# A change to a kernel

A Trainium2 kernel in raw Bass for eight cores. Each change is traced through the code before it is run; then its result is given, and at the end why.

## The reference

~~~python
import math
import jax, jax.numpy as jnp
from jax import lax
import numpy as np
D_MODEL = 2048
BATCH = 8
SEQ = 2048
DEPTH = 1
HEAD_DIM = 64
MIX_WIDTH = D_MODEL
DIFF_WIDTH = MIX_WIDTH // 2
DIFF_HEADS = DIFF_WIDTH // (2 * HEAD_DIM)
SWA_WIDTH = MIX_WIDTH - DIFF_WIDTH
SWA_Q_HEADS = SWA_WIDTH // HEAD_DIM
SWA_KV_HEADS = SWA_Q_HEADS // 4
SWA_GROUP = SWA_Q_HEADS // SWA_KV_HEADS
WINDOW = 128
Q_BLOCK = 128
D_FF = -(-8 * D_MODEL // (3 * 256)) * 256
RMS_EPS = 1e-5
DIFF_Q_COLS = DIFF_HEADS * 2 * HEAD_DIM
DIFF_K_COLS = DIFF_HEADS * 2 * HEAD_DIM
DIFF_V_COLS = DIFF_HEADS * 2 * HEAD_DIM
SWA_Q_COLS = SWA_Q_HEADS * HEAD_DIM
SWA_K_COLS = SWA_KV_HEADS * HEAD_DIM
SWA_V_COLS = SWA_KV_HEADS * HEAD_DIM
IN_COLS = DIFF_Q_COLS + DIFF_K_COLS + DIFF_V_COLS + SWA_Q_COLS + SWA_K_COLS + SWA_V_COLS
def alibi_slopes(n_heads):
    return np.array([2.0 ** (-8.0 * (h + 1) / n_heads) for h in range(n_heads)], dtype=np.float32)
def lambda_init_fn(layer_idx):
    return 0.8 - 0.6 * math.exp(-0.3 * layer_idx)
def rmsnorm(x, w):
    xf = x.astype(jnp.float32)
    y = xf * lax.rsqrt(jnp.mean(xf * xf, axis=-1, keepdims=True) + RMS_EPS)
    return (y * w.astype(jnp.float32)).astype(x.dtype)
def diff_attention(q, k, v, lq1, lk1, lq2, lk2, subln_w, lambda_init):
    B, S = q.shape[0], q.shape[1]
    nblk = S // Q_BLOCK
    lam = (jnp.exp(jnp.sum(lq1.astype(jnp.float32) * lk1.astype(jnp.float32)))
           - jnp.exp(jnp.sum(lq2.astype(jnp.float32) * lk2.astype(jnp.float32)))
           + lambda_init)
    slopes = jnp.asarray(alibi_slopes(DIFF_HEADS))
    scale = HEAD_DIM ** -0.5
    kpos = jnp.arange(S)
    qb = q.reshape(B, nblk, Q_BLOCK, DIFF_HEADS, 2, HEAD_DIM).transpose(1, 0, 2, 3, 4, 5)
    def one_block(args):
        qblk, n = args
        qpos = n * Q_BLOCK + jnp.arange(Q_BLOCK)
        s = jnp.einsum('bqhcd,bkhcd->bhcqk', qblk, k).astype(jnp.float32) * scale
        dist = (qpos[:, None] - kpos[None, :]).astype(jnp.float32)
        s = s - slopes[None, :, None, None, None] * dist
        s = jnp.where(dist >= 0, s, -jnp.inf)
        p = jax.nn.softmax(s, axis=-1)
        a = p[:, :, 0] - lam * p[:, :, 1]
        return jnp.einsum('bhqk,bkhe->bqhe', a.astype(v.dtype), v)
    o = lax.map(one_block, (qb, jnp.arange(nblk)))
    o = o.transpose(1, 0, 2, 3, 4).reshape(B, S, DIFF_HEADS, 2 * HEAD_DIM)
    o = rmsnorm(o, subln_w) * (1.0 - lambda_init)
    return o.reshape(B, S, DIFF_HEADS * 2 * HEAD_DIM)
def swa_sink_attention(q, k, v, sinks):
    B, S = q.shape[0], q.shape[1]
    nblk = S // WINDOW
    scale = HEAD_DIM ** -0.5
    qb = q.reshape(B, nblk, WINDOW, SWA_KV_HEADS, SWA_GROUP, HEAD_DIM)
    def band(t):
        tp = jnp.pad(t, ((0, 0), (WINDOW, 0), (0, 0), (0, 0)))
        tb = tp.reshape(B, nblk + 1, WINDOW, SWA_KV_HEADS, HEAD_DIM)
        return jnp.concatenate([tb[:, :-1], tb[:, 1:]], axis=2)
    kb, vb = band(k), band(v)
    s = jnp.einsum('bnqhgd,bnkhd->bnhgqk', qb, kb).astype(jnp.float32) * scale
    i = jnp.arange(WINDOW)[:, None]
    j = jnp.arange(2 * WINDOW)[None, :]
    dist = WINDOW + i - j
    blk = jnp.arange(nblk)[:, None, None]
    valid = (dist >= 0) & (dist < WINDOW) & (blk * WINDOW - WINDOW + j >= 0)
    slopes = jnp.asarray(alibi_slopes(SWA_Q_HEADS)).reshape(SWA_KV_HEADS, SWA_GROUP)
    s = s - slopes[:, :, None, None] * dist.astype(jnp.float32)
    s = jnp.where(valid[None, :, None, None], s, -jnp.inf)
    sink = jnp.broadcast_to(
        sinks.astype(jnp.float32).reshape(SWA_KV_HEADS, SWA_GROUP)[None, None, :, :, None, None],
        s.shape[:-1] + (1,))
    p = jax.nn.softmax(jnp.concatenate([s, sink], axis=-1), axis=-1)[..., :-1]
    o = jnp.einsum('bnhgqk,bnkhd->bnqhgd', p.astype(v.dtype), vb)
    return o.reshape(B, S, SWA_Q_HEADS * HEAD_DIM)
def setup_inputs(seed: int = 0) -> dict:
    key = jax.random.key(seed)
    ks = jax.random.split(key, 16)
    f32 = jnp.float32
    nrm = lambda k, shape, s: jax.random.normal(k, shape, f32) * s
    return {
        "x": nrm(ks[0], (BATCH, SEQ, D_MODEL), 1.0),
        "attn_norm_w": 1.0 + nrm(ks[1], (DEPTH, D_MODEL), 0.02),
        "w_in": nrm(ks[2], (DEPTH, D_MODEL, IN_COLS), D_MODEL ** -0.5),
        "lambda_q1": nrm(ks[3], (DEPTH, HEAD_DIM), 0.1),
        "lambda_k1": nrm(ks[4], (DEPTH, HEAD_DIM), 0.1),
        "lambda_q2": nrm(ks[5], (DEPTH, HEAD_DIM), 0.1),
        "lambda_k2": nrm(ks[6], (DEPTH, HEAD_DIM), 0.1),
        "subln_w": 1.0 + nrm(ks[7], (DEPTH, 2 * HEAD_DIM), 0.02),
        "sinks": nrm(ks[8], (DEPTH, SWA_Q_HEADS), 0.5),
        "w_out": nrm(ks[9], (DEPTH, MIX_WIDTH, D_MODEL), MIX_WIDTH ** -0.5),
        "ffn_norm_w": 1.0 + nrm(ks[10], (DEPTH, D_MODEL), 0.02),
        "w_gate": nrm(ks[11], (DEPTH, D_MODEL, D_FF), D_MODEL ** -0.5),
        "w_up": nrm(ks[12], (DEPTH, D_MODEL, D_FF), D_MODEL ** -0.5),
        "w_down": nrm(ks[13], (DEPTH, D_FF, D_MODEL), D_FF ** -0.5),
        "final_norm_w": 1.0 + nrm(ks[14], (D_MODEL,), 0.02),
    }
def reference(x, attn_norm_w, w_in, lambda_q1, lambda_k1, lambda_q2, lambda_k2, subln_w,
              sinks, w_out, ffn_norm_w, w_gate, w_up, w_down, final_norm_w):
    B, S = x.shape[0], x.shape[1]
    splits = np.cumsum([DIFF_Q_COLS, DIFF_K_COLS, DIFF_V_COLS, SWA_Q_COLS, SWA_K_COLS]).tolist()
    for l in range(DEPTH):
        lambda_init = lambda_init_fn(l)
        h = rmsnorm(x, attn_norm_w[l])
        proj = jnp.einsum('bsd,dc->bsc', h, w_in[l])
        qa, ka, va, qs, ksw, vs = jnp.split(proj, splits, axis=-1)
        oa = diff_attention(
            qa.reshape(B, S, DIFF_HEADS, 2, HEAD_DIM),
            ka.reshape(B, S, DIFF_HEADS, 2, HEAD_DIM),
            va.reshape(B, S, DIFF_HEADS, 2 * HEAD_DIM),
            lambda_q1[l], lambda_k1[l], lambda_q2[l], lambda_k2[l], subln_w[l], lambda_init)
        ob = swa_sink_attention(
            qs.reshape(B, S, SWA_Q_HEADS, HEAD_DIM),
            ksw.reshape(B, S, SWA_KV_HEADS, HEAD_DIM),
            vs.reshape(B, S, SWA_KV_HEADS, HEAD_DIM),
            sinks[l])
        mixed = jnp.concatenate([oa, ob], axis=-1)
        x = x + jnp.einsum('bsc,cd->bsd', mixed, w_out[l])
        h = rmsnorm(x, ffn_norm_w[l])
        g = jnp.einsum('bsd,df->bsf', h, w_gate[l])
        u = jnp.einsum('bsd,df->bsf', h, w_up[l])
        x = x + jnp.einsum('bsf,fd->bsd', jax.nn.silu(g) * u, w_down[l])
    return rmsnorm(x, final_norm_w)
~~~

## The kernel

This version passes the check below. Parts that the changes do not touch are left out, as marked.

~~~python
import math
from dataclasses import dataclass, field
import numpy as np
import concourse.bass as bass
import concourse.mybir as mybir
from concourse.bass_utils import run_bass_kernel_spmd
F32 = mybir.dt.float32
BF16 = mybir.dt.bfloat16
AF = mybir.ActivationFunctionType
ALU = mybir.AluOpType
AX = mybir.AxisListType
S = 2048
D = 2048
NK = 16
GT = 512
EPS = 1e-5
LAMBDA_INIT = 0.8 - 0.6 * math.exp(-0.3 * 0)
SLOPE_D = [2.0 ** (-8.0 * (h + 1) / 8) for h in range(8)]
SLOPE_S = [2.0 ** (-8.0 * (h + 1) / 16) for h in range(16)]
NSLOT = 5
NOBF = 2
XAHEAD = 4
NPT = 4
LAG = 3
THIRDS = [(0, 15), (15, 30), (30, 44)]
SPANS = [(t, 0, GT) for _ in range(2) for t in range(4)] + [(0, 0, GT), (1, 0, GT), (2, 0, GT),
                                                           (3, 0, 256), (3, 256, 384), (3, 384, GT)]
NSPAN = len(SPANS)
UNITS = ([("d", h) for h in range(7, 1, -1)] + [("w", c, i) for c in range(2) for i in range(4)]
         + [("d", 1), ("d", 0)])
KBUF = [0, 1, 0, 1, 0, 1] + [0] * 4 + [1] * 4 + [0, 1]
VBUF = [0, 0, 1, 1, 0, 0] + [1] * 8 + [0, 0]
VSET = {4: 2, 6: 4, 14: 3}
def heads_of(u):
    return [u[1], u[1]] if u[0] == "d" else [8 * u[1] + u[2], 8 * u[1] + 4 + u[2]]
def chunk_of(u):
    return u[1] if u[0] == "d" else 8 + 4 * u[1] + u[2]
def qk_columns():
    cols = [np.arange(128) + h * 128 for h in range(8)]
    cols += [np.arange(128) + 1024 + h * 128 for h in range(8)]
    for c in range(2):
        for i in range(4):
            a, b = 8 * c + i, 8 * c + 4 + i
            cols.append(np.concatenate([np.arange(64) + 3072 + a * 64, np.arange(64) + 3072 + b * 64]))
    cols += [np.arange(128) + 4096 + c * 128 for c in range(2)]
    return cols
def v_columns():
    cols = [np.concatenate([np.arange(128) + 2048 + h * 128 for h in (a, a - 1)]) for a in (7, 5, 3, 1)]
    return cols + [np.arange(256) + 4352]
def out_rows():
    rows = [np.arange(1024)]
    for c in range(2):
        for i in range(4):
            for hd in (8 * c + i, 8 * c + 4 + i):
                rows.append(1024 + hd * 64 + np.arange(64))
    return np.concatenate(rows)
@dataclass
class Dense:
# ... lines 59 to 64 left out
    cost: float = 1.0
    first: bool = False
    k0: int = 0
    bank: int = 0
    cols: tuple = (0, GT)
    sid: int = -1
    seq: int = 0
@dataclass
class Item:
    job: int
    mms: list
    exps: list
    blocks: list
    masks: list
    first: bool = False
    last: bool = False
BIAS_G = [(h, dd) for h in range(7, 1, -1) for dd in range(-3, 13)]
BIAS_D = [(0, h, d) for h in (1, 0) for d in range(5)] + [(1, h, d) for h in range(16) for d in range(2)]
BIAS_AT = {("g",) + b: n for n, b in enumerate(BIAS_G)}
BIAS_AT.update({b: len(BIAS_G) + n for n, b in enumerate(BIAS_D)})
NBIAS = len(BIAS_AT)
def far(h, d):
    return d > 0 and SLOPE_D[h] * (128 * (d - 1) + 1) > 124.0
def items_of(u, g, job):
    T0 = 4 * g
    out = []
    if u[0] == "d" and u[1] >= 2:
        h = u[1]
        for kt in range(T0):
            nq = sum(not far(h, T0 + j - kt) for j in range(4))
            if nq:
                b = BIAS_AT["g", h, T0 - kt]
                out.append(Item(job, [(kt, 0, nq, 0)], [(0, nq * 128, (b, b))],
                                [(kt, q, q * 128) for q in range(nq)], []))
        b = [BIAS_AT["g", h, -j] for j in range(4)]
        out.append(Item(job, [(T0, 0, 4, 0)], [(0, 512, (b[0], b[0]))],
                        [(T0, q, q * 128) for q in range(4)], [(0, 1, "C")]))
        out.append(Item(job, [(T0 + 1, 1, 3, 0), (T0 + 3, 3, 1, 384)],
# ... lines 103 to 121 left out
class Plan:
    def __init__(self):
        self.steps = []
        self.groups = []
        self.items = []
        self.jobs = []
# ... lines 128 to 132 left out
        self.banks = list(range(8))
# ... lines 134 to 137 left out
    def step(self, *s):
        self.steps.append(s)
    def bank(self):
        b = self.banks[self.turn % len(self.banks)]
        self.turn += 1
        return b
    def piece(self, *p):
        self.pieces.append(p)
        self.piece_last.append(-1)
        r = len(self.pieces) - 1
        slot = r if r <= NSLOT else (r - 1) % NSLOT
        self.slot.append(slot)
        self.slot_turn.append(self.slot[:r].count(slot) + 1)
        return r
    def follower(self, r):
        return None if r == NSLOT else r + NSLOT + (1 if r < NSLOT else 0)
    def begin(self, grp):
        n = len(self.groups)
        self.groups.append(grp)
        grp.bank = self.bank()
        grp.first = any(self.piece_last[r] < 0 for r in grp.pieces)
        kind = {"o": "x2", "d": "x2"}.get(grp.kind, grp.kind)
        self.empty[kind] += 1
        grp.seq = self.empty[kind]
        for r in grp.pieces:
            self.piece_last[r] = n
        return n
    def projections(self, units):
        out = []
        for n in units:
            u = UNITS[n]
            first_of_c = u[0] == "w" and u[2] == 0
            qrow = u[1] if u[0] == "d" else 16 + 4 * u[1] + u[2]
            r = self.piece("wi", qrow)
            out += [Dense("q", qrow, tg, [r], n) for tg in range(4)]
            if u[0] == "d" or first_of_c:
                krow = 8 + u[1] if u[0] == "d" else 24 + u[1]
                r = self.piece("wi", krow)
                out += [Dense("k", krow, tg, [r], n) for tg in range(4)]
            if n in VSET:
                rs = [self.piece("wv", VSET[n], half) for half in range(2)]
                out += [Dense("v", VSET[n], tt, rs, n, count=32, cost=0.5) for tt in range(8)]
        return out
    def whole(self, grp, empty=True):
        n = self.begin(grp)
        self.step("mm", n, 0, grp.count)
        if empty:
            self.step("ev", n)
        self.release(n)
        return n
    def release(self, n):
        for r in self.groups[n].pieces:
            if r in self.final and self.final[r] == id(self.groups[n]):
                if self.follower(r) is not None:
                    self.step("ld", self.follower(r))
    def stretch(self, groups):
        assert not self.rest
        self.rest = groups
        for grp in groups:
            for r in grp.pieces:
                self.final[r] = id(grp)
    def fill(self, cost):
        self.owed += cost
        while self.rest and self.owed >= 0.5:
            grp = self.rest[0]
            if self.done == 0:
                self.current = self.begin(grp)
            k = min(grp.count - self.done, max(1, int(self.owed / grp.cost + 0.5)))
            self.step("mm", self.current, self.done, self.done + k)
            self.owed -= k * grp.cost
            self.done += k
            if self.done == grp.count:
                self.rest.pop(0)
                self.done = 0
                self.step("ev", self.current)
                self.release(self.current)
                self.after_group()
    def after_group(self):
        for f in self.hooks:
            f()
    def flush(self):
        self.fill(1e6)
        self.owed = 0.0
    def run_jobs(self, jobs, reserve):
        lists = []
        for (n, g) in jobs:
            j = len(self.jobs)
            its = items_of(UNITS[n], g, j)
            first = len(self.items) + sum(len(x) for x in lists)
            lists.append(its)
            self.jobs.append((n, g, first, first + len(its) - 1))
        total = sum(len(x) for x in lists)
        work = sum((grp.count - (self.done if i == 0 else 0)) * grp.cost for i, grp in enumerate(self.rest))
        each = max(0.0, work - reserve * len(jobs)) / total
        boundary = min(reserve, work / len(jobs))
        for its in lists:
            for it in its:
                self.items.append(it)
                i = len(self.items) - 1
                self.step("qk", i)
                if i >= 1 and self.items[i - 1].masks:
                    self.step("mk", i - 1)
                self.fill(each / 2)
                self.later()
                if i >= LAG:
                    self.pv(i - LAG, boundary)
                self.fill(each / 2)
                self.rest_of_output()
    def pv(self, i, boundary):
        if self.items[i].first:
            self.fill(boundary)
        self.step("pv", i)
        if self.items[i].last:
            j = self.items[i].job
            self.step("f1", j)
            self.half_done.append(j)
            self.due.append([1, j])
    def rest_of_output(self):
        while self.half_done:
            self.step("f1b", self.half_done.pop(0))
    def later(self):
        for d in list(self.due):
            d[0] -= 1
            if d[0] < 0:
                self.due.remove(d)
                self.step("f2", d[1])
                self.step("tr", d[1])
    def drain(self, last_masks=True):
        n = len(self.items)
        if self.items[n - 1].masks:
            self.step("mk", n - 1)
        for i in range(n - LAG, n):
            self.fill(3)
            self.later()
            self.pv(i, 6)
            self.fill(3)
            self.rest_of_output()
        for _ in range(3):
            self.fill(3)
            self.later()
    def build(self):
        self.final = {}
        self.owed = 0.0
        self.due = []
        self.hooks = []
        self.half_done = []
        self.opening()
        self.banks, self.turn = [0, 1], 0
        nu = len(UNITS)
        for s in range(nu - 2):
            self.stretch(self.projections([s + 1]))
            self.run_jobs([(s, g) for g in range(4)], 12 if UNITS[s][0] == "d" else 6)
            self.flush()
        p = self.projections([nu - 1])
        self.stretch([p[4 * (i % 2) + i // 2] for i in range(8)])
        kept = self.rest[-2:]
        self.rest = self.rest[:-2]
        self.run_jobs([(nu - 2, g) for g in range(4)] + [(nu - 1, 0), (nu - 1, 1)], 6)
        self.flush()
        self.rest = kept
        self.run_jobs([(nu - 1, 2)], 12)
        self.flush()
        self.outproj_a(nu)
        self.outproj_b()
        self.ffn(0)
        self.ffn(1)
    def opening(self):
        q, k = self.piece("wi", UNITS[0][1]), self.piece("wi", 8 + UNITS[0][1])
        v = [[self.piece("wv", a, half) for half in range(2)] for a in range(2)]
        for r in range(NSLOT + 1):
            self.step("ld", r)
        waiting = []
        for tg in range(4):
            gq, gk = Dense("q", UNITS[0][1], tg, [q]), Dense("k", 8 + UNITS[0][1], tg, [k])
            gv = [Dense("v", a, 2 * tg + i, v[a], 2 * a, count=32, cost=0.5) for a in range(2) for i in range(2)]
            if tg == 3:
                for grp in (gq, gk, gv[1], gv[3]):
                    for r in grp.pieces:
                        self.final[r] = id(grp)
            self.step("x", tg, 0)
            if tg:
                self.step("rb", tg - 1)
            for n in waiting[:2]:
                self.step("ev", n)
            self.step("x", tg, 1)
            for n in waiting[2:]:
                self.step("ev", n)
            waiting = [self.begin(gq), self.begin(gk)]
            for i in range(NK):
                for n in waiting:
                    self.step("mm", n, i, i + 1)
            for n in waiting:
                self.release(n)
            waiting.append(self.whole(gv[0], False))
            self.step("S", tg, self.bank())
            waiting.append(self.whole(gv[1], False))
            self.step("B", tg, self.bank())
            waiting += [self.whole(x, False) for x in gv[2:]]
        self.step("rb", 3)
        for n in waiting:
            self.step("ev", n)
    def outproj_a(self, nu):
        self.step("xa", 0)
        while self.due:
            self.later()
        for d in range(1, XAHEAD):
            self.step("xa", d)
        groups = []
        for d in range(NK):
            r = self.piece("wo", d)
            groups += [Dense("o", d, tg, [r], sid=4 + tg) for tg in range(2)]
        groups[1], groups[2] = groups[2], groups[1]
        for grp in groups:
            for r in grp.pieces:
                self.final[r] = id(grp)
        self.hooks = [self.square_last, self.next_x]
        self.sums = []
        self.rest = groups[:12]
        self.run_jobs([(nu - 1, 3)], 12)
        self.drain()
        self.flush()
        self.banks = list(range(8))
        self.step("wide")
        self.rest = groups[12:]
        for _ in range(3):
            self.fill(8)
            self.later()
        self.flush()
        self.step("xb")
        self.sums_out()
        self.hooks = []
        assert not self.due
    def next_x(self):
        grp = self.groups[-1]
        if grp.tg == 1 and grp.a + XAHEAD < NK:
            self.step("xa", grp.a + XAHEAD)
    def square_last(self):
        grp = self.groups[-1]
        self.step("sq", grp.sid, grp.a)
        self.sums_out()
        if grp.a:
            self.sums.append((grp.sid, grp.a))
    def sums_out(self):
        while self.sums:
            self.step("ac", *self.sums.pop(0))
    def outproj_b(self):
        groups = []
# ... lines 385 to 407 left out
        fo = [(8 + tg, d) for d in range(NK) for tg in (0, 1)] if half == 1 else []
        sid = 6 if half == 0 else 8
# ... lines 410 to 450 left out
    def last_third(self):
        for d in range(7, NK):
            self.step("lw", d)
        fo = []
        for sid in range(10, NSPAN):
            tg, c0, c1 = SPANS[sid]
            for d in range(NK):
                self.whole(Dense("d", d, tg, [], count=14, k0=2, cols=(c0, c1), sid=sid))
                self.square_last()
                if sid > 10 and d == 1:
                    self.step("S", sid - 1, self.bank())
                if sid > 10 and d == 3:
                    self.step("B", sid - 1, self.bank())
                    fo += [(sid - 1, x) for x in range(NK)]
                if fo:
                    self.step("fo", *fo.pop(0))
                if fo and sid >= 12:
                    self.step("fo", *fo.pop(0))
            self.sums_out()
        for f in fo:
            self.step("fo", *f)
        self.step("S", NSPAN - 1, self.bank())
        self.step("B", NSPAN - 1, self.bank())
        for d in range(NK):
            self.step("fo", NSPAN - 1, d)
def build_nc():
    nc = bass.Bass("TRN2", target_bir_lowering=False)
    PE, ACT, DVE, POOL, SP = nc.tensor, nc.scalar, nc.vector, nc.gpsimd, nc.sync
    plan = Plan()
    steps, groups, items, jobs, pieces = plan.steps, plan.groups, plan.items, plan.jobs, plan.pieces
    def din(name, shape):
        return nc.dram_tensor(name, shape, F32, kind="ExternalInput").ap()
    xT = din("xT", [D, S])
    wi = din("wi", [26, 128, 2048])
    wv = din("wv", [5, 2, 128, 2048])
    wo = din("wo", [16, 128, 2048])
    wg = din("wg", [44, 128, 2048])
    wu = din("wu", [44, 128, 2048])
    wd = din("wd", [16, 128, 44 * 128])
    params = din("params", [128, 448])
    out = nc.dram_tensor("out", [D, S], F32, kind="ExternalOutput").ap()
    x2s = nc.dram_tensor("x2s", [32, 128, GT], F32, kind="Internal").ap()
    xT_k = xT.rearrange("(k p) n -> p k n", p=128)
    base = 16512
    at_a, at_b = base, base + 65536
    at_c = at_b + 65536
    at_e = at_c + 47616
    at_d = at_e + 8192
    at_f = at_d + NSLOT * 4096
    def at(name, shape, dt, offset):
        return nc.alloc_sbuf_tensor_at(name, shape, dt, offset=offset)
    hT = at("hT", [128, NK, S], BF16, at_a)
    X2 = at("X2", [128, NK, 1024], F32, at_a)
    stage = [at(f"stage{i}", [128, NK, GT], F32, at_b + i * 32768) for i in range(2)]
    OB = at("OB", [128, NK, S], BF16, at_b)
    Qb = [at(f"Q{i}", [128, S], BF16, at_c + i * 4096) for i in range(2)]
    Kb = [at(f"K{i}", [128, S], BF16, at_c + 8192 + i * 4096) for i in range(2)]
    Vd = [at(f"Vd{i}", [128, 16, 2, 130], BF16, at_c + 16384 + i * 8448) for i in range(2)]
    Vs = at("Vs", [128, 16, 4, 66], BF16, at_c + 16384 + 8448)
    pT = at("pT", [128, NPT, 2, GT], BF16, at_c + 33280)
    ost = at("ost", [128, 4, 128], F32, at_c + 41472)
    sqo = at("sqo", [128, 4, 128], F32, at_c + 43520)
# ... lines 513 to 518 left out
    XS = at("XS", [128, 8, GT], F32, at_c + 16384)
    RS = at("RS", [128, 3, GT], F32, at_c + 41472)
# ... lines 521 to 524 left out
    def const(name, shape, dt):
        n = 2 if dt == BF16 else 4
        for q in shape[1:]:
            n *= q
        t = at(name, shape, dt, place["at"])
        place["at"] += (n + 31) // 32 * 32
        return t
# ... lines 532 to 558 left out
    ps = nc.alloc_psum_tensor("ps", [128, 8, GT], F32)
    def sem(name):
        return nc.alloc_semaphore(name)
# ... lines 562 to 570 left out
    s_st = [sem(f"s_st{d}") for d in range(NK)]
    s_sl = sem("s_sl")
# ... lines 573 to 580 left out
    s_exp = sem("s_exp")
# ... lines 582 to 588 left out
    s_fr = sem("s_fr")
# ... lines 590 to 594 left out
    s_fo = sem("s_fo")
# ... lines 596 to 598 left out
    exp_end, mk_end, diff_seq = [], [], {}
    ne = nm = 0
    for it in items:
# ... lines 602 to 628 left out
    for i, it in enumerate(items):
        for (kt, q, col) in it.blocks:
            last_of[it.job, q] = i
    def q_row(u):
        return u[1] if u[0] == "d" else 16 + 4 * u[1] + u[2]
    def k_row(u):
        return 8 + u[1] if u[0] == "d" else 24 + u[1]
    def v_set(u):
        return (7 - u[1]) // 2 if u[0] == "d" else 4
    def v_block(n, kt, m):
        u = UNITS[n]
        if u[0] == "d":
            return Vd[VBUF[n]][:, kt, 1 - u[1] % 2, :]
        return Vs[:, kt, 2 * u[1] + m, :]
    def pv_place(n, m, q):
        if UNITS[n][0] == "w":
            return 5 + m, q * 66
        return (5 + m, q * 130) if q < 3 else (7, m * 130)
    def tile_of(tg, d, c0=0, c1=GT):
        return X2[:, d, tg % 2 * GT + c0:tg % 2 * GT + c1]
    def acc_of(sid):
        tg, c0, c1 = SPANS[sid]
        return acc_in[tg % 2][:] if sid < 4 else rbc[:, 2 + tg % 2, c0:c1]
    def rbc_of(sid):
        tg, c0, c1 = SPANS[sid]
        return rbc[:, tg if sid < 4 else tg % 2, c0:c1]
    def kept(d, f):
        return OB[:, d % 8 * 2 + f // 7, d // 8 * 1024 + f % 7 * 128:d // 8 * 1024 + (f % 7 + 1) * 128]
    def score_bank(i, m):
        return 2 + (2 * i + m) % 3
    def slot(r):
        s = plan.slot[r]
        return wr[:, s, :] if s < NSLOT else wx[:]
    def turned(j):
        return s_tr[j % NOBF], 64 * (j // NOBF + 1)
    def pe_program():
        freed = [None] * 8
        st = {"x2": 0, "glu": 0, "third": -1}
        def take(b, sem_, value):
            if freed[b] is not None:
                PE.wait_ge(*freed[b])
            freed[b] = (sem_, value)
        def inputs(n, grp, i):
            if grp.kind == "q" and grp.unit == 0:
                PE.wait_ge(s_hT, grp.tg * 16 + i + 1)
            if grp.kind == "o" and i == 0 and grp.a == 0:
                last_j = len(jobs) - 4 + grp.tg
                for j in range(last_j - NOBF + 1, last_j + 1):
                    PE.wait_ge(*turned(j))
            if grp.kind == "g" and i == 0 and grp.a == 0:
                PE.wait_ge(s_h2, 16 * (grp.tg + 1) if grp.tg < 2 else 64)
            if grp.kind == "d" and i == 0 and st["third"] != (grp.tg // 2, grp.k0):
                PE.wait_ge(s_glu, st["glu"] - 2)
            if grp.kind == "d" and i == grp.count - 1 and st["third"] != (grp.tg // 2, grp.k0):
                PE.wait_ge(s_glu, st["glu"])
                st["third"] = (grp.tg // 2, grp.k0)
        def dense(n, a, b):
            grp = groups[n]
            if a == 0:
                take(grp.bank, n_sum[grp.kind], grp.seq)
                if not grp.pieces and grp.sid == 10:
                    PE.wait_ge(s_wl[grp.a], 32)
                if grp.first:
                    for r in grp.pieces:
                        PE.wait_ge(s_w[plan.slot[r]], 16 * plan.slot_turn[r])
            for i in range(a, b):
                inputs(n, grp, i)
# ... lines 696 to 702 left out
                else:
                    rhs = {"q": hT, "k": hT, "d": act}.get(grp.kind, OB)
                    c = (grp.tg % 2 if grp.kind == "d" else grp.tg) * GT
                    c0, c1 = grp.cols
                    ins = PE.matmul(out=ps[:, grp.bank, c0:c1],
                                    lhsT=w[:, i * 128:(i + 1) * 128] if grp.pieces else kept(grp.a, i),
                                    rhs=rhs[:, i, c + c0:c + c1], start=(i == 0), stop=(i == grp.count - 1))
                if i == grp.count - 1:
                    ins.then_inc(s_dg, 1)
            if grp.kind == "u" and b == grp.count:
                st["glu"] += 1
        def scores(i):
            it = items[i]
            n, g, first, last = jobs[it.job]
            u = UNITS[n]
            if it.first:
                PE.wait_ge(s_qke, max(qk_ready["q", q_row(u), g], qk_ready["k", k_row(u), g]))
            if i >= 1:
                PE.wait_ge(s_exp, exp_end[i - 1][0])
            else:
                for m in range(3):
                    take(2 + m, s_exp, 1)
            for x, (kt, q0, nq, col) in enumerate(it.mms):
                for m in range(2):
                    r = slice(m * 64, (m + 1) * 64)
                    c = (4 * g + q0) * 128
                    ins = PE.matmul(out=ps[:, score_bank(i, m), col:col + nq * 128],
                                    lhsT=Kb[KBUF[n]][r, kt * 128:(kt + 1) * 128],
                                    rhs=Qb[n % 2][r, c:c + nq * 128], start=True, stop=True)
                    if x == len(it.mms) - 1:
                        ins.then_inc(s_qk, 1)
        def values(i):
            it = items[i]
            n, g, first, last = jobs[it.job]
            u = UNITS[n]
            if it.first:
                if it.job:
                    PE.wait_ge(s_fr, it.job)
                else:
                    for b in (5, 6, 7):
                        take(b, s_fr, 1)
                PE.wait_ge(s_vev, v_ready[v_set(u), 2 * g + 1])
                st["opened"] = set()
                if u[0] == "w" and jobs[it.job - 1][0] != n and UNITS[n - 1][0] == "d":
                    PE.wait_ge(s_von, 3)
            if it.masks:
                PE.wait_ge(s_msk, mk_end[i])
            else:
                PE.wait_ge(s_exp, exp_end[i][1])
            for x, (kt, q, col) in enumerate(it.blocks):
                for m in range(2):
                    b, c = pv_place(n, m, q)
                    v = v_block(n, kt, m)
                    w = 130 if u[0] == "d" else 66
                    ins = PE.matmul(out=ps[:, b, c:c + w], lhsT=pT[:, i % NPT, m, col:col + 128], rhs=v,
                                    start=b not in st["opened"], stop=last_of[it.job, q] == i, skip_group_check=True)
                    st["opened"].add(b)
            ins.then_inc(s_pv, 1)
        def sums(sid, b):
            acc = acc_of(sid)
            n = (SPANS[sid][2] - SPANS[sid][1]) // 128
            take(b, s_v, sid + 1)
            PE.wait_ge(s_ac, ac_done[sid])
            for j in range(n):
                ins = PE.matmul(out=ps[:, b, j:j + 1], lhsT=acc[:, j * 128:(j + 1) * 128], rhs=ones[:, 0:1],
                                start=(j == 0), stop=True, skip_group_check=True)
            ins.then_inc(s_S, 1)
        def spread(sid, b):
            take(b, s_rb, sid + 1)
            PE.wait_ge(s_rs, sid + 1)
            for j in range((SPANS[sid][2] - SPANS[sid][1]) // 128):
                ins = PE.matmul(out=ps[:, b, j * 128:(j + 1) * 128],
                                lhsT=rst[:, sid, j:j + 1].broadcast_to([128, 128]), rhs=identf[:],
                                start=(j == 0), stop=True, skip_group_check=True)
            ins.then_inc(s_B, 1)
        PE.wait_ge(s_set_pool, 12)
        PE.wait_ge(s_von, 2)
        for s in steps:
            if s[0] == "wide":
# ... lines 782 to 787 left out
            elif s[0] == "qk":
                scores(s[1])
            elif s[0] == "pv":
                values(s[1])
            elif s[0] == "S":
                sums(*s[1:])
            elif s[0] == "B":
                spread(*s[1:])
    def act_program():
        st = {"ring": 0}
        b_at = {}
        def exps(i):
            it = items[i]
            if i == 0:
                ACT.wait_ge(s_ac, 60)
            if i >= NPT:
                ACT.wait_ge(s_pv, i - NPT + 1)
            for m in range(2):
                ACT.wait_ge(s_qk, 2 * i + m + 1)
                for (col, nc_, b) in it.exps:
                    ACT.activation(out=pT[:, i % NPT, m, col:col + nc_], in_=ps[:, score_bank(i, m), col:col + nc_],
                                   func=AF.Exp, scale=0.125, bias=bias[:, b[m]:b[m] + 1]).then_inc(s_exp, 1)
        def square(sid, k, src):
            if k == 0:
                if sid >= 2:
                    ACT.wait_ge(s_S, min(sid - 1, 10))
                dst = acc_of(sid)
            else:
                r = st["ring"]
                st["ring"] += 1
                n = 3 if sid < 4 else 2
                if r >= n:
                    ACT.wait_ge(s_ac, r - n + 1)
                dst = sq_in[:, r % 3, :] if sid < 4 else sqr[:, r % 2, SPANS[sid][1]:SPANS[sid][2]]
            ACT.activation(out=dst, in_=src, func=AF.Square).then_inc(s_sq, 1)
        def empty(n):
            grp = groups[n]
            if grp.kind == "v":
                ACT.wait_ge(s_dg, n + 1)
                if grp.a < 2:
                    ACT.wait_ge(s_rs, grp.tg // 2 + 1)
                for j in range(2):
# ... lines 830 to 835 left out
                    ins = ACT.activation(out=dst, in_=src, func=AF.Copy, scale=rst[:, t // 4, t % 4:t % 4 + 1])
                ins.then_inc(s_vev, 1)
            elif grp.kind == "g":
                ACT.wait_ge(s_dg, n + 1)
# ... lines 840 to 843 left out
        def rstd_out(sid):
            ACT.wait_ge(s_B, sid + 1)
            if sid in (4, 5):
                ACT.wait_ge(s_qke, 104)
            elif sid in (6, 7):
                ACT.wait_ge(s_h2, 32)
            elif sid in (8, 9):
                ACT.wait_ge(s_h2, 64)
            elif sid >= 10:
                ACT.wait_ge(s_fo, 32)
            ACT.activation(out=rbc_of(sid), in_=ps[:, b_at[sid], 0:SPANS[sid][2] - SPANS[sid][1]],
                           func=AF.Copy).then_inc(s_rb, 1)
        def constants():
            ACT.wait_ge(s_set_dve, 4)
            ACT.activation(out=lsm[:, 2:4], in_=lsm[:, 0:2], func=AF.Exp).then_inc(s_set_act, 1)
            ACT.wait_ge(s_set_pool, 12)
            for h in range(16):
                ACT.activation(out=sinkp[:, h:h + 1], in_=Td[:, 0:1], func=AF.Exp, scale=SLOPE_S[h],
                               bias=sinkbc[:, h:h + 1]).then_inc(s_set_act, 1)
# ... lines 863 to 885 left out
    def dve_program():
        st = {"sq": 0, "ac": 0, "dch": 0, "h2": 0, "x2": {}}
        sq_at = {}
        def chained(ins):
            ins.then_inc(s_dch, 1)
            st["dch"] += 1
        def add_square(sid, k):
            DVE.wait_ge(s_sq, sq_at[sid, k])
            if st["ac"]:
                DVE.wait_ge(s_ac, st["ac"])
            r = st["ac"]
            acc = acc_of(sid)
            src = sq_in[:, r % 3, :] if sid < 4 else sqr[:, r % 2, SPANS[sid][1]:SPANS[sid][2]]
            st["ac"] += 1
            DVE.tensor_tensor(out=acc, in0=acc, in1=src, op=ALU.add).then_inc(s_ac, 1)
# ... lines 901 to 949 left out
        def mask(i):
            it = items[i]
            DVE.wait_ge(s_exp, exp_end[i][1])
            for x, (col, nb, which) in enumerate(it.masks):
                tile = (maskC if which == "C" else maskP)[:]
                for m in range(2 if nb > 1 else 1):
# ... lines 956 to 959 left out
                    else:
                        blk = pT[:, i % NPT, :, col:col + 128]
                        ins = DVE.tensor_tensor(out=blk, in0=blk, in1=tile.unsqueeze(1).broadcast_to([128, 2, 128]),
                                                op=ALU.mult)
            ins.then_inc(s_msk, 1)
        def diff_output(j, last):
            DVE.wait_ge(s_pv, last + 1)
            o5 = ps[:, 5, 0:390].rearrange("p (q e) -> p q e", e=130)
            o6 = ps[:, 6, 0:390].rearrange("p (q e) -> p q e", e=130)
# ... lines 969 to 979 left out
            for q in range(4):
                src = o6[:, q, 0:128] if q < 3 else o7[:, 1, 0:128]
                ins = DVE.scalar_tensor_tensor(out=ost[:, q, :], in0=src, scalar=rn[:, q:q + 1], in1=ost[:, q, :],
                                               op0=ALU.mult, op1=ALU.add)
            ins.then_inc(s_fr, 1)
        def head_squares(j):
            DVE.wait_ge(s_fr, j + 1)
            chained(DVE.tensor_tensor(out=sqo[:], in0=ost[:], in1=ost[:], op=ALU.mult))
            DVE.wait_ge(s_dch, st["dch"])
            chained(DVE.tensor_reduce(out=ssq[:], in_=sqo[:], axis=AX.X, op=ALU.add))
            DVE.wait_ge(s_dch, st["dch"])
            DVE.tensor_scalar(out=vq[:], in0=ssq[:], scalar1=1.0 / 128, scalar2=EPS, op0=ALU.mult,
                              op1=ALU.add).then_inc(s_vq, 1)
        def window_output(j, u, last):
            DVE.wait_ge(s_pv, last + 1)
            o = [ps[:, 5 + m, 0:264].rearrange("p (q e) -> p q e", e=66) for m in range(2)]
            for m in range(2):
# ... lines 997 to 1003 left out
            for m in range(2):
                ins = DVE.tensor_tensor(out=obf[:, j % NOBF, :, m * 64:(m + 1) * 64], in0=o[m][:, :, 0:64],
                                        in1=rden[:, m, :].unsqueeze(2).broadcast_to([128, 4, 64]), op=ALU.mult)
            ins.then_inc(s_fr, 1)
        def normalised(j):
            DVE.wait_ge(s_rq, diff_seq[j])
            if j >= NOBF:
                DVE.wait_ge(*turned(j - NOBF))
            for q in range(4):
                ins = DVE.scalar_tensor_tensor(out=obf[:, j % NOBF, q, :], in0=ost[:, q, :], scalar=rq[:, q:q + 1],
                                               in1=sublnbc, op0=ALU.mult, op1=ALU.mult)
            ins.then_inc(s_obf, 1)
        def ffn_input(tg, k):
            if tg < 2:
# ... lines 1018 to 1029 left out
        def final(sid, d):
            tg, c0, c1 = SPANS[sid]
            if d == 0:
                DVE.wait_ge(s_rb, sid + 1)
            DVE.wait_ge(s_x2, x2_at[sid, d])
            dst = tile_of(tg, d, c0, c1)
            DVE.scalar_tensor_tensor(out=dst, in0=dst, scalar=nw[:, 2, d:d + 1], in1=rbc_of(sid),
                                     op0=ALU.mult, op1=ALU.mult).then_inc(s_fo, 1)
        def constants():
            DVE.wait_ge(s_par, 16)
# ... lines 1040 to 1103 left out
    def pool_program():
        st = {"set": 0}
        def made(ins):
            ins.then_inc(s_set_pool, 1)
            st["set"] += 1
        def selected(tile, op, fill, base_, pattern, cm):
            POOL.wait_ge(s_set_pool, st["set"])
            made(POOL.affine_select(out=tile[:], in_=tile[:], compare_op=op, fill=fill, base=base_, pattern=pattern,
                                    channel_multiplier=cm))
        def source(name, a, *more):
            if name == "wi":
                return wi[a], 2048
            if name == "wv":
                return wv[a, more[0]], 2048
            if name == "wd":
                f0, f1 = THIRDS[more[0]]
                return wd[a][:, f0 * 128:f1 * 128], (f1 - f0) * 128
            return {"wo": wo, "wg": wg, "wu": wu}[name][a], 2048
        def load(r):
            if r >= len(pieces):
                return
            if r > NSLOT:
                POOL.wait_ge(s_dg, plan.piece_last[before[r]] + 1)
            src, n = source(*pieces[r])
            POOL.dma_start(out=slot(r)[:, 0:n], in_=src).then_inc(s_w[plan.slot[r]], 16)
        def load_kept(d):
            if d == 0:
                POOL.wait_ge(s_dg, last_in[0] + 1)
            if d == 8:
                POOL.wait_ge(s_dg, last_in[1] + 1)
            for h in range(2):
                f0 = (THIRDS[2][0] + 7 * h) * 128
                c = d // 8 * 1024
                POOL.dma_start(out=OB[:, d % 8 * 2 + h, c:c + 896], in_=wd[d][:, f0:f0 + 896]).then_inc(s_wl[d], 16)
        before = {plan.follower(r): r for r in range(len(pieces))}
# ... lines 1139 to 1181 left out
    def sp_program():
        st = {"fo": 0, "sq": 64}
        sq_at = {}
        def x_load(tg):
            if tg == 1:
                SP.wait_ge(s_w[3], 16)
            if tg >= 2:
                SP.wait_ge(s_hT, 16 * (tg - 1))
                SP.wait_ge(s_sq, 16 * (tg - 1))
            for q in range(4):
                SP.dma_start(out=stage[tg % 2][:, 4 * q:4 * q + 4, :],
                             in_=xT_k[:, 4 * q:4 * q + 4, tg * GT:(tg + 1) * GT]).then_inc(s_x[tg % 2][q], 16)
        def second_half_x(j):
            d, tg = j // 2, 2 + j % 2
            if j >= 8:
                SP.wait_ge(s_xt[j % 8], 16 * (j // 8))
                SP.wait_ge(s_sq, sq_at[(j - 8) // 2, 2 + j % 2])
            SP.dma_start(out=XS[:, j % 8, :],
                         in_=xT[d * 128:(d + 1) * 128, tg * GT:(tg + 1) * GT]).then_inc(s_xl[j % 8], 16)
        SP.dma_start(out=par[:], in_=params).then_inc(s_par, 16)
        x_load(0)
        for tg in range(1, 4):
            x_load(tg)
        for s in steps:
            if s[0] == "xa":
                d = s[1]
                if d == 0:
                    SP.wait_ge(s_dg, 144)
                SP.dma_start(out=X2[:, d, :], in_=xT[d * 128:(d + 1) * 128, 0:1024]).then_inc(s_xa[d], 16)
            elif s[0] == "xb":
                SP.wait_ge(s_pv, len(items))
                for j in range(8):
                    second_half_x(j)
            elif s[0] == "tr":
                j = s[1]
                n, g, first, last = jobs[j]
                if j in diff_seq:
                    SP.wait_ge(s_obf, diff_seq[j])
                else:
                    SP.wait_ge(s_fr, j + 1)
                for q in range(4):
                    t = g * GT + q * 128
# ... lines 1224 to 1228 left out
            elif s[0] == "sq":
                sid, d = s[1:]
                st["sq"] += 1
                if sid in (6, 7):
                    j = 2 * d + sid - 6
                    sq_at[d, sid - 4] = st["sq"]
                    SP.wait_ge(s_x2, x2_at[sid, d])
                    SP.dma_start(out=x2s[j], in_=XS[:, j % 8, :]).then_inc(s_xt[j % 8], 16)
            elif s[0] == "rl":
                j = s[1]
                SP.wait_ge(s_xt[j % 8], 16 * (j // 8 + 1))
                if j == 0:
                    for x in range(len(jobs) - NOBF, len(jobs)):
                        SP.wait_ge(*turned(x))
                if j >= 3:
                    SP.wait_ge(s_h2, 32 + j - 2)
                SP.dma_start(out=RS[:, j % 3, :], in_=x2s[j]).then_inc(s_rl[j % 3], 16)
            elif s[0] == "fo":
                sid, d = s[1:]
                tg, c0, c1 = SPANS[sid]
                st["fo"] += 1
                SP.wait_ge(s_fo, st["fo"])
                SP.dma_start(out=out[d * 128:(d + 1) * 128, tg * GT + c0:tg * GT + c1],
                             in_=tile_of(tg, d, c0, c1)).then_inc(s_st[d] if sid < 10 else s_sl, 16)
            elif s[0] == "xr":
                d = s[1]
                SP.wait_ge(s_st[d], 32)
                SP.dma_start(out=X2[:, d, :].rearrange("p (t n) -> p t n", t=2),
                             in_=x2s[2 * d:2 * d + 2].rearrange("j p n -> p j n")).then_inc(s_xa[d], 16)
        for d in range(NK):
            SP.wait_ge(s_st[d], 32)
        SP.wait_ge(s_sl, 16 * 16 * (NSPAN - 10))
    pe_program()
    act_program()
    dve_program()
    pool_program()
    sp_program()
    return nc
_NC_CACHE = {}
def kernel(x, attn_norm_w, w_in, lambda_q1, lambda_k1, lambda_q2, lambda_k2, subln_w, sinks, w_out,
           ffn_norm_w, w_gate, w_up, w_down, final_norm_w):
    f = lambda a: np.ascontiguousarray(np.asarray(a, dtype=np.float32))
    x = f(x)
    w_in, w_out, w_gate, w_up, w_down = (f(w)[0] for w in (w_in, w_out, w_gate, w_up, w_down))
    def by_column(w, cols):
        return w[:, cols].reshape(-1, 128, len(cols)).transpose(1, 0, 2).reshape(128, -1)
    vset = [by_column(w_in, c) for c in v_columns()]
    norms = [f(attn_norm_w)[0], f(ffn_norm_w)[0], f(final_norm_w)]
    small = [f(a)[0] for a in (sinks, subln_w, lambda_q1, lambda_k1, lambda_q2, lambda_k2)]
    shared = {
# ... lines 1279 to 1284 left out
        "params": f(np.concatenate([w.reshape(16, 128).T for w in norms] + [np.tile(v, (128, 1)) for v in small], axis=1)),
# ... lines 1286 to 1293 left out
~~~

## The check

Each version is built for the chip and then run in the instruction-level simulator with its race detector on. The run must end, and the outputs must be finite and agree with the reference within bounds. A version can fail by a data race, a semaphore race, a deadlock, NaN or inf, wrong values, a read of memory that it has not written, or a refusal by the build. The simulator fills memory that was never written with NaN and refuses most reads of bytes that still belong to an earlier tile. The race detector takes semaphore waits and drains, with what follows from them, as order. Queue order serves between TensorE's matmuls and transposes, except in the row-tile case below; on another engine it does not order a compute instruction's write after an earlier compute instruction's read, whatever the distance. It also counts as data races, when nothing orders them, two engines on one PSUM bank and 32-partition quadrant, reads included; two matmuls from different row tiles of one tiling mode into one bank and quadrant; and two Pool instructions in which different Q7 cores both read or both write the same 16 partitions, the cores being counted from each operand's start partition. A wait on an engine's compute instruction covers its earlier compute instructions. Most reads of SBUF or PSUM bytes last written under another tensor's name are refused, padding included.

## Change 1, to the kernel above

~~~diff
--- before.py
+++ after.py
@@ -21,7 +21,7 @@
 NOBF = 2
 XAHEAD = 4
 NPT = 4
-LAG = 3
+LAG = 2
 THIRDS = [(0, 15), (15, 30), (30, 44)]
 SPANS = [(t, 0, GT) for _ in range(2) for t in range(4)] + [(0, 0, GT), (1, 0, GT), (2, 0, GT),
                                                            (3, 0, 256), (3, 256, 384), (3, 384, GT)]
@@ -78,6 +78,7 @@
     masks: list
     first: bool = False
     last: bool = False
+    banks: tuple = ()
 BIAS_G = [(h, dd) for h in range(7, 1, -1) for dd in range(-3, 13)]
 BIAS_D = [(0, h, d) for h in (1, 0) for d in range(5)] + [(1, h, d) for h in range(16) for d in range(2)]
 BIAS_AT = {("g",) + b: n for n, b in enumerate(BIAS_G)}
@@ -230,19 +231,50 @@
         work = sum((grp.count - (self.done if i == 0 else 0)) * grp.cost for i, grp in enumerate(self.rest))
         each = max(0.0, work - reserve * len(jobs)) / total
         boundary = min(reserve, work / len(jobs))
+        paired = all(UNITS[n][0] == "w" for (n, g) in jobs)
         for its in lists:
+            if paired and all(UNITS[self.jobs[it.job][0]][0] == "w" for it in self.items[self.valued:]):
+                self.pair(its, each, boundary)
+                continue
             for it in its:
-                self.items.append(it)
-                i = len(self.items) - 1
-                self.step("qk", i)
-                if i >= 1 and self.items[i - 1].masks:
-                    self.step("mk", i - 1)
+                i = self.scores(it, (2, 3, 4))
+                if i >= 1 and self.items[i - 1].masks and i - 1 >= self.masked:
+                    self.masks(i - 1)
                 self.fill(each / 2)
                 self.later()
                 if i >= LAG:
-                    self.pv(i - LAG, boundary)
+                    self.values_to(i - LAG, boundary)
                 self.fill(each / 2)
                 self.rest_of_output()
+    def scores(self, it, banks):
+        it.banks = tuple(banks[(self.score_turn + m) % len(banks)] for m in range(2))
+        self.score_turn += 2
+        self.items.append(it)
+        self.step("qk", len(self.items) - 1)
+        return len(self.items) - 1
+    def masks(self, i):
+        if self.items[i].masks and i >= self.masked:
+            self.step("mk", i)
+        self.masked = max(self.masked, i + 1)
+    def values_to(self, last, boundary):
+        while self.valued <= last:
+            self.pv(self.valued, boundary)
+            self.valued += 1
+    def pair(self, its, each, boundary):
+        first = len(self.items)
+        for i in range(self.masked, first):
+            self.masks(i)
+        self.score_turn = 0
+        for it in its:
+            self.scores(it, (2, 3, 4, 7))
+        self.fill(each)
+        self.later()
+        self.values_to(first - 1, boundary)
+        self.rest_of_output()
+        self.fill(each / 2)
+        self.masks(first)
+        self.fill(each / 2)
+        self.masks(first + 1)
     def pv(self, i, boundary):
         if self.items[i].first:
             self.fill(boundary)
@@ -264,9 +296,8 @@
                 self.step("tr", d[1])
     def drain(self, last_masks=True):
         n = len(self.items)
-        if self.items[n - 1].masks:
-            self.step("mk", n - 1)
-        for i in range(n - LAG, n):
+        self.masks(n - 1)
+        for i in range(self.valued, n):
             self.fill(3)
             self.later()
             self.pv(i, 6)
@@ -283,6 +314,8 @@
         self.half_done = []
         self.opening()
         self.banks, self.turn = [0, 1], 0
+        self.score_turn = 0
+        self.masked = self.valued = 0
         nu = len(UNITS)
         for s in range(nu - 2):
             self.stretch(self.projections([s + 1]))
@@ -346,7 +379,7 @@
         for d in range(NK):
             r = self.piece("wo", d)
             groups += [Dense("o", d, tg, [r], sid=4 + tg) for tg in range(2)]
-        groups[1], groups[2] = groups[2], groups[1]
+        groups[:6] = groups[0:6:2] + groups[1:6:2]
         for grp in groups:
             for r in grp.pieces:
                 self.final[r] = id(grp)
@@ -464,7 +497,7 @@
                     fo += [(sid - 1, x) for x in range(NK)]
                 if fo:
                     self.step("fo", *fo.pop(0))
-                if fo and sid >= 12:
+                if fo and sid == 12:
                     self.step("fo", *fo.pop(0))
             self.sums_out()
         for f in fo:
@@ -490,6 +523,7 @@
     params = din("params", [128, 448])
     out = nc.dram_tensor("out", [D, S], F32, kind="ExternalOutput").ap()
     x2s = nc.dram_tensor("x2s", [32, 128, GT], F32, kind="Internal").ap()
+    out_k = out.rearrange("(k p) n -> p k n", p=128)
     xT_k = xT.rearrange("(k p) n -> p k n", p=128)
     base = 16512
     at_a, at_b = base, base + 65536
@@ -654,8 +688,6 @@
         return rbc[:, tg if sid < 4 else tg % 2, c0:c1]
     def kept(d, f):
         return OB[:, d % 8 * 2 + f // 7, d // 8 * 1024 + f % 7 * 128:d // 8 * 1024 + (f % 7 + 1) * 128]
-    def score_bank(i, m):
-        return 2 + (2 * i + m) % 3
     def slot(r):
         s = plan.slot[r]
         return wr[:, s, :] if s < NSLOT else wx[:]
@@ -663,7 +695,8 @@
         return s_tr[j % NOBF], 64 * (j // NOBF + 1)
     def pe_program():
         freed = [None] * 8
-        st = {"x2": 0, "glu": 0, "third": -1}
+        last_exp = {}
+        st = {"exp": 0, "x2": 0, "glu": 0, "third": -1}
         def take(b, sem_, value):
             if freed[b] is not None:
                 PE.wait_ge(*freed[b])
@@ -717,16 +750,22 @@
             u = UNITS[n]
             if it.first:
                 PE.wait_ge(s_qke, max(qk_ready["q", q_row(u), g], qk_ready["k", k_row(u), g]))
-            if i >= 1:
-                PE.wait_ge(s_exp, exp_end[i - 1][0])
-            else:
-                for m in range(3):
-                    take(2 + m, s_exp, 1)
+            owner = [last_exp.get(b, 0) for b in it.banks]
+            if 7 in it.banks and 7 not in last_exp:
+                PE.wait_ge(s_fr, it.job - 1)
+            if i == 0:
+                for b in (2, 3, 4):
+                    take(b, s_exp, 1)
+            elif max(owner) > st["exp"]:
+                st["exp"] = max(owner)
+                PE.wait_ge(s_exp, st["exp"])
+            for m in range(2):
+                last_exp[it.banks[m]] = exp_end[i][m]
             for x, (kt, q0, nq, col) in enumerate(it.mms):
                 for m in range(2):
                     r = slice(m * 64, (m + 1) * 64)
                     c = (4 * g + q0) * 128
-                    ins = PE.matmul(out=ps[:, score_bank(i, m), col:col + nq * 128],
+                    ins = PE.matmul(out=ps[:, it.banks[m], col:col + nq * 128],
                                     lhsT=Kb[KBUF[n]][r, kt * 128:(kt + 1) * 128],
                                     rhs=Qb[n % 2][r, c:c + nq * 128], start=True, stop=True)
                     if x == len(it.mms) - 1:
@@ -738,6 +777,8 @@
             if it.first:
                 if it.job:
                     PE.wait_ge(s_fr, it.job)
+                    if u[0] == "d" and 7 in last_exp:
+                        PE.wait_ge(s_exp, last_exp.pop(7))
                 else:
                     for b in (5, 6, 7):
                         take(b, s_fr, 1)
@@ -805,7 +846,7 @@
             for m in range(2):
                 ACT.wait_ge(s_qk, 2 * i + m + 1)
                 for (col, nc_, b) in it.exps:
-                    ACT.activation(out=pT[:, i % NPT, m, col:col + nc_], in_=ps[:, score_bank(i, m), col:col + nc_],
+                    ACT.activation(out=pT[:, i % NPT, m, col:col + nc_], in_=ps[:, it.banks[m], col:col + nc_],
                                    func=AF.Exp, scale=0.125, bias=bias[:, b[m]:b[m] + 1]).then_inc(s_exp, 1)
         def square(sid, k, src):
             if k == 0:
@@ -1247,9 +1288,14 @@
                 sid, d = s[1:]
                 tg, c0, c1 = SPANS[sid]
                 st["fo"] += 1
-                SP.wait_ge(s_fo, st["fo"])
-                SP.dma_start(out=out[d * 128:(d + 1) * 128, tg * GT + c0:tg * GT + c1],
-                             in_=tile_of(tg, d, c0, c1)).then_inc(s_st[d] if sid < 10 else s_sl, 16)
+                if sid < NSPAN - 2:
+                    SP.wait_ge(s_fo, st["fo"])
+                    SP.dma_start(out=out[d * 128:(d + 1) * 128, tg * GT + c0:tg * GT + c1],
+                                 in_=tile_of(tg, d, c0, c1)).then_inc(s_st[d] if sid < 10 else s_sl, 16)
+                elif d % 4 == 3:
+                    SP.wait_ge(s_fo, st["fo"])
+                    SP.dma_start(out=out_k[:, d - 3:d + 1, tg * GT + c0:tg * GT + c1],
+                                 in_=X2[:, d - 3:d + 1, tg % 2 * GT + c0:tg % 2 * GT + c1]).then_inc(s_sl, 16)
             elif s[0] == "xr":
                 d = s[1]
                 SP.wait_ge(s_st[d], 32)
@@ -1257,7 +1303,7 @@
                              in_=x2s[2 * d:2 * d + 2].rearrange("j p n -> p j n")).then_inc(s_xa[d], 16)
         for d in range(NK):
             SP.wait_ge(s_st[d], 32)
-        SP.wait_ge(s_sl, 16 * 16 * (NSPAN - 10))
+        SP.wait_ge(s_sl, 16 * (16 * (NSPAN - 12) + 4 * 2))
     pe_program()
     act_program()
     dve_program()
~~~

### Trace

1. The diff in order.
 - `LAG` goes from 3 to 2, and `Item` gains `banks`.
 - `run_jobs` now calls `scores`, `masks`, `values_to`, and for window units `pair`, which uses score banks 2, 3, 4, 7.
 - `drain` starts at `self.valued`; `build` initialises three counters.
 - `outproj_a` reorders its first six groups.
 - `last_third` takes a second `fo` only at `sid == 12`.
 - `out_k` is added and `score_bank` removed.
 - PE `scores` waits per bank through `last_exp`; `values` adds a wait for bank 7; `exps` reads `it.banks`.
 - SP stores spans 12 and 13 four rows at a time, and the final `s_sl` count changes.

2. Are score banks still protected in unpaired items? With banks (2,3,4) and turn 0, items take (2,3), (4,2), (3,4). Item 1 reuses bank 2, owned by item 0 with m=0, so PE waits `exp_end[0][0]`. Item 2 takes 3 (item 0, m=1) and 4 (item 1, m=0), so the maximum is `exp_end[1][0]`. This equals the removed wait `exp_end[i - 1][0]`. Item 0 still runs `take` on 2, 3, 4. Skipping when `max(owner) <= st["exp"]` is sound because PE has already waited that high.

3. Where does pairing begin? UNITS 6 to 13 are the window units. At the first window job the unvalued items are diff items, so the `all(...)` test is false and the job runs unpaired. `items_of` for windows is partly left out; `pair` masks `first` and `first + 1`, which fits two items per job. After its second item f+1, `values_to(f-1)` leaves `valued = f`, so only window items remain and the next job p is paired. The first pair takes (2,3) and (4,7), since `score_turn` is reset to 0. Owners 2, 3, 4 come from earlier items via `last_exp`. A middle pair waits for the previous pair's exps on the same four banks. After the last pair `score_turn` is 4, so the diff item takes (3,4), again with owners looked up.

4. Is bank 7 free at its first score write? Diff values put q=3 there, and `diff_output` reads it, its last instruction incrementing `s_fr`. First pair job p has p-1 as the unpaired window job and p-2 as the last diff job. `PE.wait_ge(s_fr, it.job - 1)` means p-1 outputs, that is jobs 0 to p-2. Those `f1` steps stand before the pair, because every diff item is valued by then. Window values use only `5 + m`, so nobody else writes 7.

5. And on the way back? The first diff job after the windows runs `PE.wait_ge(s_exp, last_exp.pop(7))` before its first value matmul. The last window exps are earlier steps, and later diff scores use only 2, 3, 4. TensorE write against ScalarE read of bank 7 is therefore ordered; the Trainium skill's PSUM page makes any such overlap in one bank and quadrant an error. The two row tiles of a score, m=0 and m=1, always go to different banks.

6. Do pT slots or the queues deadlock? `exps(i)` waits `s_pv >= i-3`. In a pair f, f+1, issue of both scores precedes values of f-2 and f-1. `exps(f+1)` needs f-2 value items finished, namely items 0 to f-3, already issued in the prior pair. Scores of f+1 wait for exps of f-1, which need values through f-5. On return to diff items, item i+1 needs values through i-3, while `values_to(i-2)` ran before it. Every wait points to an earlier step.

7. Are masks emitted once, in order? Unpaired item i emits i-1 when `i - 1 >= self.masked`. `pair` first covers `range(self.masked, first)`, then its own two. The following diff item finds `masked == i` and emits nothing. `drain` calls `masks(n-1)`, guarded likewise. The counts behind `mk_end` are partly left out, but item order is kept. DVE order in a pair is `f1` of the previous job, then its masks; values of f follow in the next pair.

8. Can the slower `later` overrun obf? It is called once per pair. Job j-3 becomes due in pair j-2, is counted to 0 in j-1, and issues `tr` in pair j, before `values_to` emits `f1(j-1)`, which writes the same slot of NOBF=2. At the diff boundary: job p-2's `f2` and `tr` come at the second pair, before `f1(p)`. At the exit, `tr(L-2)` comes at the first diff item, before `f1(L)` at the second. The issue order thus admits a wait for `turned(j - NOBF)`; the lines of `window_output` that would hold it are left out. ost is unused by windows.

9. Output projection order. The slice gives d0t0, d1t0, d2t0, d0t1, d1t1, d2t1. `xa` 0 to 3 are already issued, so rows 0 to 2 have their x. d0t1 carries the tg=1 `turned` waits before any other tg=1 group; d1t0 and d2t0 need only tg=0. Weight piece wo2 follows the second half of V set 3, released earlier; wo5 follows wo0, released at the fourth group and needed later still. Squares: ring entry for d2t0 waits for r-1 additions, all made in the opening, and d1t1 for d1t0's addition, whose `ac` step precedes its waiter, since `sums_out` follows each `sq`.

10. Is the grouped store right? NSPAN is 14, so spans 12 and 13 are (3,256,384) and (3,384,512). SP counts every `fo` step but acts at d=3, 7, 11, 15; waiting `st["fo"]` covers the preceding three finals, since `fo` pops in order. Span 11's sixteen rows are consumed within span 12 (two per d from d=3), so spans do not interleave. Source `X2[:, d-3:d+1, 512+c0:512+c1]` and target `out_k[:, d-3:d+1, ...]` are both [128, 4, 128], with row k*128+p matching. Increments: spans 10 and 11 give 32 DMAs, spans 12 and 13 give 8; 16*(16*2 + 4*2) = 640 equals the new wait.

11. With LAG 2, does any Q, K or V reuse break? Values run earlier, not later, for diff items; windows read Vs, whose set was projected in unit 5, and K of unit 10 goes to the other buffer. Set 3 for unit 14 goes to Vd0, last read by unit 5. The evacuation waits of Q and K are left out, but all the reads they could concern are issued earlier.

12. Weighing: no step ended in a fault. The riskiest access is the first score write into bank 7, closed by `PE.wait_ge(s_fr, it.job - 1)`, with the return closed by `last_exp.pop(7)`. The remaining doubt lies in unprinted lines, such as the `wide` branch and the waits in `window_output`. The forecast is that this version passes.

Verdict before the run: it passes the check (chance of passing: 86 in 100).

### Result

The version passed the check. It also gave the right result on a Trainium2 chip.

## Why change 1 passed

A near version produced NaN or inf:

~~~text
NonfiniteError: dt.float32@ps_set+3712:[[4096, 128], [1, 384]]_acted has 8606 nonfinite elements, 17.508951822916664%
~~~

From that version to this one:

~~~diff
--- before.py
+++ after.py
@@ -234,5 +234,5 @@
         paired = all(UNITS[n][0] == "w" for (n, g) in jobs)
         for its in lists:
-            if paired and len(its) == 2:
+            if paired and all(UNITS[self.jobs[it.job][0]][0] == "w" for it in self.items[self.valued:]):
                 self.pair(its, each, boundary)
                 continue
~~~

The riskiest place is the hand-over of PSUM bank 7 from diff values to window scores. The code decides it: pairing may start only when no diff item is still to be valued.

`all(UNITS[self.jobs[it.job][0]][0] == "w" for it in self.items[self.valued:])` keeps job 24, the first window job, on banks 2, 3, 4. Job 25 is the first pair, and `PE.wait_ge(s_fr, it.job - 1)` then waits for 24 outputs, jobs 0 to 23, so bank 7 is drained.

The near version tests `len(its) == 2` and pairs job 24. Its wait is for 23, while job 23 (head 2) is still open. Scores overwrite columns 128 to 511 of bank 7, then the pending diff `pv` steps write columns 0 to 259 and, in columns 128 to 259, replace the scores. Those items are not `first`, so the wait with `last_exp.pop(7)` does not hold them.

The message fits. Offset 3712 is 7 × 512 + 128, and 384 columns is a three-block score item. Columns 128 to 259 overlap: 132 × 128 = 16896 cells, of which 8606 is 51%. Likely the head's unnormalised sums are huge, and `AF.Exp` overflows where they are positive; the bias lines are left out. An unordered PE write against the ScalarE read, which the PSUM page calls a collision, stands there too; not run on a chip.

The trace in hindsight. The forecast was right. Step 4, with step 3, decided it: the `all(...)` test sends the first window job down the unpaired path, so the first pair's `it.job - 1` covers every diff job. Recounted, the first pair is job 25 and the wait is 24. Step 5 closed the return.



The near run confirms that the test in step 3 is needed. Step 3 took two items per window job from partly unprinted `items_of`; step 7 left the counts behind `mk_end` open, step 8 the waits of `window_output`, step 11 the evacuation waits of Q and K. The pass settles these doubts for the checker, and the chip run gave the right result.

To carry over. When a schedule change lends an accumulator's PSUM bank to another use, check that the switch tests for values still pending, and count which job's output the first borrowing wait really covers.
